# A change to a kernel

A Trainium2 kernel in raw Bass. Each change is traced through the code before it is run; then its result is given, and at the end why.

## The inputs

From the reference program:

~~~python
D_MODEL = 1024
BATCH = 1
SEQ = 256
DEPTH = 2
MEM_LEN = 256
MIX_WIDTH = D_MODEL
HG_WIDTH = MIX_WIDTH // 2
HG_HEADS = 4
HG_DK = HG_WIDTH // HG_HEADS
HG_DV = HG_WIDTH // HG_HEADS
HG_CHUNK = 64
ATT_WIDTH = MIX_WIDTH - HG_WIDTH
ATT_HEADS = 8
ATT_DH = ATT_WIDTH // ATT_HEADS
DILATED_PATTERNS = ((128, 1), (512, 4), (2048, 16))
ROPE_THETA = 10000.0
X_HEADS = 4
X_DH = D_MODEL // X_HEADS
N_GROUPS = 4
EXPERTS_PER_GROUP = 4
N_EXPERTS = N_GROUPS * EXPERTS_PER_GROUP
TOP_K_IN_GROUP = 2
EXPERT_FF = 512
NORM_EPS = 1e-6
IN_PROJ_WIDTH = 4 * HG_WIDTH + 3 * ATT_WIDTH
IN_SPLITS = (HG_WIDTH, 2 * HG_WIDTH, 3 * HG_WIDTH, 4 * HG_WIDTH,
             4 * HG_WIDTH + ATT_WIDTH, 4 * HG_WIDTH + 2 * ATT_WIDTH)
kernel_name = 'hybrid_hgrn2_dilated_attn_hmoe'
F32 = jnp.float32
_drawn_inputs = setup_inputs
def setup_inputs(seed: int = 0) -> dict:
    key = jax.random.key(seed)
    ks = jax.random.split(key, 24)
    def w(k, shape, fan_in):
        return jax.random.normal(k, shape, F32) * (fan_in ** -0.5)
    def gain(k, shape):
        return 1.0 + 0.02 * jax.random.normal(k, shape, F32)
    return {
        'x': jax.random.normal(ks[0], (BATCH, SEQ, D_MODEL), F32),
        'mem': jax.random.normal(ks[1], (BATCH, MEM_LEN, D_MODEL), F32),
        'positions': (jnp.arange(SEQ, dtype=jnp.int32)[None, :]
                      + jax.random.randint(ks[2], (BATCH, 1), 0, 4096, dtype=jnp.int32)),
        'norm_mix': gain(ks[3], (DEPTH, D_MODEL)),
        'w_in': w(ks[4], (DEPTH, D_MODEL, IN_PROJ_WIDTH), D_MODEL),
        'hg_lower_bounds': 1.0 + 0.1 * jax.random.normal(ks[5], (DEPTH, HG_WIDTH), F32),
        'hg_out_norm': gain(ks[6], (DEPTH, HG_WIDTH)),
        'w_out': w(ks[7], (DEPTH, MIX_WIDTH, D_MODEL), MIX_WIDTH),
        'norm_cross': gain(ks[8], (DEPTH, D_MODEL)),
        'norm_mem': gain(ks[9], (DEPTH, D_MODEL)),
        'wq_x': w(ks[10], (DEPTH, D_MODEL, D_MODEL), D_MODEL),
        'wkv_x': w(ks[11], (DEPTH, D_MODEL, 2 * D_MODEL), D_MODEL),
        'wo_x': w(ks[12], (DEPTH, D_MODEL, D_MODEL), D_MODEL),
        'norm_ffn': gain(ks[13], (DEPTH, D_MODEL)),
        'w_router_group': w(ks[14], (DEPTH, D_MODEL, N_GROUPS), D_MODEL),
        'w_router_expert': w(ks[15], (DEPTH, D_MODEL, N_EXPERTS), D_MODEL),
        'w_gate': w(ks[16], (DEPTH, N_EXPERTS, D_MODEL, EXPERT_FF), D_MODEL),
        'w_up': w(ks[17], (DEPTH, N_EXPERTS, D_MODEL, EXPERT_FF), D_MODEL),
        'w_down': w(ks[18], (DEPTH, N_EXPERTS, EXPERT_FF, D_MODEL), EXPERT_FF),
        'norm_final': gain(ks[19], (D_MODEL,)),
    }
def setup_inputs(seed=0):
    import zlib
    import numpy as np
    out = dict(_drawn_inputs(seed))
    spreads = {}
    factors = {'norm_cross': 4.041, 'norm_mem': 3.051, 'norm_final': 2.844}
    for name, (base, spread) in spreads.items():
        noise = np.random.default_rng([zlib.crc32(name.encode()), seed]).standard_normal(out[name].shape)
        drawn = base * np.exp(spread * noise) if base else spread * noise
        out[name] = __import__('jax').numpy.asarray(drawn.astype(out[name].dtype))
    for name, factor in factors.items():
        out[name] = (out[name] * factor).astype(out[name].dtype)
    return out
~~~

## The kernel

This version passes the check below. Parts that the changes do not touch are left out, as marked.

~~~python
# ... lines 1 to 3 stand in the diff
from concourse import mybir
P = 128
ALU = mybir.AluOpType
ACT = mybir.ActivationFunctionType
F32 = mybir.dt.float32
I32 = mybir.dt.int32
BF16 = mybir.dt.bfloat16
AX = mybir.AxisListType.X
D = 1024
C = D // P
T = 256
M = T // P
DEPTH = 2
HG_HEADS = 4
ATT_HEADS = 8
DH = 64
X_HEADS = 4
X_DH = D // X_HEADS
N_GROUPS = 4
N_EXPERTS = 16
FF = 512
W = 512
NEG = -1.0e30
EPS = 1e-6
# ... lines 28 to 37 stand in the diff
    jobs += [(f"{name}{k}", "A") for name in ("hf", "hq") for k in range(2)]
# ... lines 39 to 51 stand in the diff
    jobs += [(f"sx{g}{m}", "A") for g in range(2) for m in range(M)]
    jobs += [(f"pt0{jb}", "D") for jb in range(2)] + [("px0", "D"), ("px1", "A")]
# ... lines 54 to 57 left out
JOBS = job_list()
NAMES = [n for n, _ in JOBS]
NJ = len(JOBS)
# ... lines 61 to 66 stand in the diff
    order = []
    for layer in range(DEPTH):
# ... lines 69 to 71 left out
    places, at, tenants = {}, 0, {}
    for layer, key, slot in order:
        if slot is None:
            slot, at = at % SLOTS, at + 1
# ... lines 76 to 80 left out
SCORES = [(0, (0, 2, 4, 6)), (0, (1, 3, 5, 7)), (1, (0, 2)), (1, (1, 3)), (1, (4, 6)), (1, (5, 7))]
# ... lines 82 to 84 left out
DENSE_JOBS = 20
# ... lines 86 to 90 left out
        more = p + 1 < PAIRS
# ... lines 92 to 98 left out
    def __init__(self, eng, sem, base=0):
        self.eng, self.sem, self.base, self.n = eng, sem, base, 0
    def link(self, ins):
        self.n += 1
        ins.then_inc(self.sem, 1)
        self.eng.wait_ge(self.sem, self.base + self.n)
def trunk(nc, x_in, mem_in, pos_in, inv_in, gains_in, og_in, w_mix, w_router, w_experts, nf_in, out):
    ctx = ExitStack()
    with ctx:
        def sb(name, shape, dt=F32):
            return ctx.enter_context(nc.sbuf_tensor(name, shape, dt))
        def sem(name):
            return ctx.enter_context(nc.semaphore(name))
        ring = sb("ring", [P, SLOTS, 4096])
        x = sb("x", [P, M, D])
# ... lines 114 to 134 stand in the diff
        og = sb("og", [P, W])
        cosT = sb("cosT", [P, M, 32])
        sinT = sb("sinT", [P, M, 32])
        sm = sb("sm", [P, 112])
        wsm = sb("wsm", [P, 242])
        early = PT[:, 2, 6:8, :].rearrange("p a t -> p (a t)")
        gates = sb("gates", [P, M, N_EXPERTS])
        before = sb("before", [P, P], BF16)
# ... lines 143 to 153 left out
        ss = sm[:, 0:2]
        rstd = sm[:, 2:4]
# ... lines 156 to 162 stand in the diff
        expo = sm[:, 76:84]
        mss = sm[:, 84:86]
# ... lines 165 to 168 left out
        banks = [ctx.enter_context(nc.psum_tensor(f"bank{i}", [P, W], F32)) for i in range(8)]
        loaded = [sem(f"loaded{s}") for s in range(SLOTS + 1)]
        kv_loaded, kv_done, kv_emptied = sem("kv_loaded"), sem("kv_done"), sem("kv_emptied")
        router_loaded = sem("router_loaded")
        late_reset = sem("late_reset")
# ... lines 174 to 178 left out
        zeroed = sem("zeroed")
# ... lines 180 to 186 left out
        empt = {"A": sem("emptied_by_scalar"), "D": sem("emptied_by_vector")}
# ... lines 188 to 192 left out
        k_done = sem("k_done")
        tot_done = sem("tot_done")
        rot_done = sem("rot_done")
        gate_exp = sem("gate_exp")
# ... lines 197 to 202 stand in the diff
        y_done = sem("y_done")
# ... lines 204 to 230 left out
        r_loaded = [[sem(f"r_loaded{l}_{q}") for q in range(2)] for l in range(DEPTH)]
# ... lines 232 to 238 stand in the diff
            who = EMPTIER[name]
            eng.wait_ge(empt[who], L * EMPTIED[who] + NTH[name])
        def slot_view(slot):
            return ring[:, slot, :] if slot < SLOTS else late[:, 0:C * W]
        def unit(name, L=0):
            return slot_view(PLACES[L, name][0]).rearrange("p (c n) -> p c n", c=C)
# ... lines 245 to 250 stand in the diff
        off = 0
# ... lines 252 to 277 left out
        rank = PT[:, 1, 1, 0:32].rearrange("p (m n) -> p m n", m=M)
# ... lines 279 to 291 left out
        def either_way(eng, L, routed, dense, routed_first=None, routed_last=None, dense_first=None, dense_last=None):
# ... lines 293 to 310 left out
        def _(sp):
            for m in range(M):
                sp.dma_start(E[:, m * D:(m + 1) * D], mem_in[m * P:(m + 1) * P, :]).then_inc(mem_loaded[m], 16)
                if m == 0:
                    sp.dma_start(gains[:, :, 0:36], gains_in).then_inc(gains_loaded, 16)
            def wait_free(L, key):
# ... lines 317 to 323 stand in the diff
                    sp.wait_ge(slots_read, 3 * PAIRS * l + 3 * old[0] + old[1] // 2 + 1)
                elif UNITS.index(old) < KV_UNITS:
                    sp.wait_ge(kv_done, 2 * UNITS.index(old) + 2)
                else:
                    wait_job(sp, l, LAST_USE[old])
            for L in range(DEPTH):
                for u, name in enumerate(UNITS):
                    if L == 0 and u == 1:
                        with nc.allow_non_contiguous_dma(reason="small vectors, once"):
                            sp.dma_start(early[:, 0:M].bitcast(I32), pos_in.rearrange("(m p) -> p m", p=P)).then_inc(angles_loaded, 16)
# ... lines 334 to 339 left out
                    sp.dma_start(slot_view(slot), w_mix[L, u, :, :]).then_inc(loaded[slot], 16)
                for p in range(PAIRS):
                    for s in range(6):
                        wait_free(L, (p, s))
                        slot = PLACES[L, (p, s)][0]
                        sp.dma_start(slot_view(slot), w_experts[s // 2, N_EXPERTS * L + 2 * p + s % 2, :, :]).then_inc(loaded[slot], 16)
        @block.tensor
        def _(pe):
# ... lines 348 to 359 stand in the diff
                b = open_bank(L, name)
                for k, s in enumerate(src):
                    last = nc.tensor.transpose(b[:, k * P:(k + 1) * P], s, ident[:, :])
                close(last)
            def by_columns(src, m, c2):
                return [src[:, m, (4 * c2 + k) * P:(4 * c2 + k + 1) * P] for k in range(4)]
            def project(L, name, lhs, m, w):
                b = open_bank(L, name)
                for c in range(C):
                    last = nc.tensor.matmul(b[:, :], lhs[:, c, m * P:(m + 1) * P], w[:, c, :], start=(c == 0), stop=(c == C - 1))
                close(last)
# ... lines 371 to 386 left out
            def next_kv(j, b):
                pe.wait_ge(kv_loaded, 16 * (j // 2 + 1))
                kv_job(j, b, kv_unit, memT)
# ... lines 390 to 399 left out
            for L in range(DEPTH):
# ... lines 401 to 415 left out
                def rows_by(name):
                    wait_unit(L, name[:2])
                    project(L, name, hT, int(name[2]), unit(name[:2], L))
                rows_by("hi0")
                for j, (name, _) in enumerate(BETWEEN):
# ... lines 421 to 424 left out
                    for m in range(M):
                        if j >= 1:
                            pe.wait_ge(q_done, 16 * L + 2 * (j - 1) + m + 1)
                        if j >= 2:
                            pe.wait_ge(k_done, 14 * L + 2 * (j - 2) + m + 1)
                        b = open_bank(L, f"lev{j}_{m}")
                        for a in range(HG_HEADS):
# ... lines 432 to 438 stand in the diff
                        rr = rot[:, (2 * w + m) * W:(2 * w + m + 1) * W]
                        transposes(L, f"{name}{m}", [rr[:, k * P:(k + 1) * P] for k in range(4)])
                pe.wait_ge(q_done, 16 * L + 16)
                pe.wait_ge(k_done, 14 * L + 14)
                b = open_bank(L, "cross")
# ... lines 444 to 451 stand in the diff
                        r = 64 * (h % 2)
# ... lines 453 to 502 stand in the diff
                    for c2 in range(2):
                        transposes(L, f"t3_{m}{c2}", by_columns(xs, m, c2))
                    wait_emptied(pe, L, f"t3_{m}1")
                    if m == 0:
                        wait_unit(L, "q0")
# ... lines 508 to 530 left out
                def memory_values(g):
                    wait_emptied(pe, L, f"pt{g}1")
                    for h in (2 * g, 2 * g + 1):
                        b = open_bank(L, f"px{h}")
                        for half in range(2):
                            n = h * T + half * P
                            for jb in range(2):
# ... lines 538 to 550 stand in the diff
                memory_values(0)
                memory_weights(1)
# ... lines 553 to 568 stand in the diff
                    for c2 in range(2):
                        transposes(L, f"t5_{m}{c2}", by_columns(xs, m, c2))
                    wait_emptied(pe, L, f"t5_{m}1")
                    if m == 0:
                        pe.wait_ge(router_loaded, 16 * (L + 1))
# ... lines 574 to 580 left out
                for m in range(M):
                    last = nc.tensor.transpose(b[:, m * NR:(m + 1) * NR], early[0:NR, m * P:(m + 1) * P], ident[0:NR, 0:NR])
# ... lines 583 to 593 stand in the diff
                NE = N_EXPERTS
                nc.tensor.matmul(b[:, 0:NE], before[:, :], chosen[:, 0, :], start=True, stop=True)
# ... lines 596 to 708 left out
        def _(act):
# ... lines 710 to 730 left out
            def squares(count, ready=None):
                for m in range(M):
                    if ready:
                        wait_emptied(act, L, f"{ready}{m}")
# ... lines 735 to 741 stand in the diff
                    wait_job(act, L, name)
                    src = bank(name)[:, :] if view is None else view
                    nc.scalar.activation(dst, src, func, scale=scale).then_inc(empt["A"], 1)
                def halves(name):
                    return bank(name)[:, :].rearrange("p (a t) -> p a t", a=2)
# ... lines 747 to 755 left out
                def next_kv(j, b):
                    empty_kv(L + 1, j, b)
                    if j % 2 and j < 7:
                        load_kv((j + 1) // 2)
# ... lines 760 to 769 left out
                for k in range(2):
                    empty(f"hq{k}", Q[:, 2 * k:2 * k + 2, :], view=halves(f"hq{k}"))
# ... lines 772 to 804 stand in the diff
                act.wait_ge(hms_done, 2 * L + 2)
                for k in range(4):
                    empty(f"qx{k}", QxT[:, 2 * k:2 * k + 2, :], view=halves(f"qx{k}"))
                for g in range(2):
                    for m in range(M):
                        act.wait_ge(xmax_done, 4 * L + 2 * g + m + 1)
                        for i in range(2):
                            h = 2 * g + i
                            last = nc.scalar.activation(Px[:, m, h, :], bank(f"sx{g}{m}")[:, i * T:(i + 1) * T], ACT.Exp,
                                                        bias=xmx[:, m, h:h + 1], scale=X_DH ** -0.5, accum_out=xden[:, m, h:h + 1])
# ... lines 815 to 820 left out
                for m in range(M):
                    last = nc.scalar.activation(lexp[:, m, :], logits[:, m, 0:N_GROUPS], ACT.Exp, bias=ngmx[:, m:m + 1],
                                                accum_out=gsum[:, m:m + 1])
                last.then_inc(lexp_done, 1)
                act.wait_ge(lmax_done, 2 * L + 2)
                nc.scalar.activation(e2[:, :], e2[:, :], ACT.Exp).then_inc(lexp_done, 1)
                if L + 1 < DEPTH:
                    for i in range(ROUTER_KV):
                        next_kv(i, banks[(NAMES.index("rank") + 1 + i) % 8])
                def load_rows(p):
                    act.dma_start(rows[p % 2], by_slot[p * P:(p + 1) * P, :]).then_inc(r_loaded[L][p % 2], 16)
                def first_loads():
                    act.wait_ge(r_sent[L], 16 * 2 * M)
                    for p in (1, 2):
                        load_rows(p)
                def routed(p):
                    act.wait_ge(r_jobs[L], ROUTED[p, "gate"])
                    nc.scalar.activation(rexp, banks[2][:, :], ACT.Exp, scale=-1.0).then_inc(r_gexp[L], 1)
                    act.wait_ge(r_jobs[L], ROUTED[p, "weights"])
                    nc.scalar.activation(gatedT, banks[7][:, 0:M * P].rearrange("p (m t) -> p m t", m=M), ACT.Copy).then_inc(r_evac[L], 1)
# ... lines 841 to 850 left out
                def dense(p):
                    n4 = 4 * p + 4
                    for b2 in range(2):
                        for m in range(M):
                            act.wait_ge(d_jobs[L], DENSE_JOBS * p + 10 * b2 + m + 1)
                            act.wait_ge(d_act[L], n4 + 2 * b2)
                            nc.scalar.activation(gexp[:, m, :], banks[m][:, :], ACT.Exp, scale=-1.0).then_inc(d_gexp[L], 1)
# ... lines 858 to 861 left out
                def dense_last():
                    if L + 1 < DEPTH:
                        for j in range(ROUTER_KV, 8):
# ... lines 865 to 871 stand in the diff
            for m in range(M):
                act.wait_ge(fin_done, m + 1)
                act.dma_start(out[m * P:(m + 1) * P, :], xs[:, m, :]).then_inc(out_done, 16)
            act.wait_ge(out_done, 16 * M)
        @block.gpsimd
        def _(pool):
            chain = Chain(pool, pool_chain)
            link = chain.link
            nc.gpsimd.memset(sm[:, :], 0.0).then_inc(zeroed, 1)
            pool.wait_ge(zeroed, 1)
            nc.gpsimd.iota(PT[:, 0, 0, :].bitcast(I32), pattern=[[1, P]], base=P, channel_multiplier=-1)
            nc.gpsimd.iota(PT[:, 1, 0, :].bitcast(I32), pattern=[[1, P]], base=0, channel_multiplier=0)
            nc.gpsimd.iota(PT[:, 1, 1, :].bitcast(I32), pattern=[[0, P]], base=0, channel_multiplier=1).then_inc(iota_done, 1)
# ... lines 885 to 888 left out
            nc.gpsimd.memset(ident[:, :], 0.0).then_inc(ident_done, 1)
# ... lines 890 to 898 stand in the diff
            for m in range(M):
# ... lines 900 to 906 left out
            for L in range(DEPTH):
# ... lines 908 to 936 left out
                with pool.If(fullest <= CAP):
                    pool.wait_ge(rows_zeroed, 16)
                    pool.wait_ge(r_slots[L], 1)
                    for m in range(M):
                        for k in range(2):
                            nc.gpsimd.indirect_dma_start(out=by_slot, out_offset=bass.IndirectOffsetOnAxis(ap=sloti[:, 2 * m + k:2 * m + k + 1], axis=0),
# ... lines 943 to 950 stand in the diff
        @block.vector
        def _(dve):
# ... lines 953 to 1005 left out
            ge, le, m4, m16 = (PT[:, 2, k, :] for k in range(1, 5))
# ... lines 1007 to 1011 left out
            link(V.tensor_scalar(m16, tmp, 0.0, None, ALU.is_equal))
# ... lines 1013 to 1025 stand in the diff
                link(V.tensor_scalar(tmp, fi, j, None, ALU.logical_shift_right))
                link(V.tensor_scalar(lev[:, j + 1, :], tmp, 1.0, None, ALU.is_equal))
# ... lines 1028 to 1044 left out
            for L in range(DEPTH):
                def emptied(ins):
                    ins.then_inc(empt["D"], 1)
                def rows_T(t, m, g0):
                    for c2 in range(2):
                        wait_job(dve, L, f"{t}_{m}{c2}")
                        emptied(V.tensor_tensor(hT[:, 4 * c2:4 * c2 + 4, m * P:(m + 1) * P],
                                                bank(f"{t}_{m}{c2}")[:, :].rearrange("p (c t) -> p c t", c=4),
                                                gains[:, L, g0 + 4 * c2:g0 + 4 * c2 + 4].unsqueeze(2).to_broadcast([P, 4, P]), ALU.mult))
# ... lines 1054 to 1080 left out
                def gate(m):
                    dve.wait_ge(gate_exp, 2 * L + m + 1)
                    g = gg[:, m, :]
                    link(V.tensor_scalar(g, g, 1.0, None, ALU.add))
                    link(V.reciprocal(g, g))
                    link(V.tensor_tensor(g, bank(f"hg{m}")[:, :], g, ALU.mult))
                    emptied(V.tensor_tensor(g, g, og[:, :], ALU.mult))
                dve.wait_ge(tot_done, 6 * L + 6)
                tj = [F] + tots
# ... lines 1090 to 1097 stand in the diff
                        dve.wait_ge(late_reset, L)
                    for m in range(M):
                        wait_job(dve, L, f"lev{j}_{m}")
# ... lines 1101 to 1105 left out
                        else:
                            h = 1 << (j - 1)
                            qv = Qm.rearrange("p a (b u i) -> p a b u i", u=2, i=h)[:, :, :, 1, :]
                            tv = tj[j - 1][:, :, m * (P // h):(m + 1) * (P // h)].rearrange("p a (b u) -> p a b u", u=2)[:, :, :, 0]
# ... lines 1110 to 1160 stand in the diff
                            wait_job(dve, L, f"{t}{n}{m}")
# ... lines 1162 to 1345 left out
    at = {"hq": (w_in, 0), "hf": (w_in, 1), "hi": (w_in, 2), "hg": (w_in, 3), "aq": (w_in, 4), "ak": (w_in, 5), "av": (w_in, 6),
          "k0": (wkv, 0), "k1": (wkv, 1), "v0": (wkv, 2), "v1": (wkv, 3), "o0": (w_out, 0), "o1": (w_out, 1),
          "q0": (wq, 0), "q1": (wq, 1), "p0": (wo, 0), "p1": (wo, 1)}
# ... lines 1349 to 1373 left out
~~~

## The check

Each version is built for the chip and then run in the instruction-level simulator with its race detector on. The run must end, and the outputs must be finite and agree with the reference within bounds. A version can fail by a data race, a semaphore race, a deadlock, NaN or inf, wrong values, a read of memory that it has not written, or a refusal by the build. The simulator fills memory that was never written with NaN and refuses most reads of bytes that still belong to an earlier tile.

## Change 1, to the kernel above

~~~diff
--- before.py
+++ after.py
@@ -1,3 +1,4 @@
+import math
 from contextlib import ExitStack
 import numpy as np
 import concourse.bass as bass
@@ -28,10 +29,10 @@
 ROPE_THETA = 10000.0
 SLOTS = 6
 LATE = SLOTS
-UNITS = ["k0", "k1", "v0", "v1", "hf", "hq", "hi", "aq", "ak", "av", "hg", "o0", "o1", "q0", "q1", "p0", "p1"]
+UNITS = ["k0", "k1", "v0", "v1", "hf", "hq", "hi", "aq", "ak", "hg", "av", "o0", "o1", "q0", "q1", "p0", "p1"]
 KV_UNITS = 4
 PAIRS = N_EXPERTS // 2
-BETWEEN = [("hi1", "A"), ("aq0", "D"), ("aq1", "D"), ("ak0", "D"), ("ak1", "D"), ("av0", "A"), ("av1", "A"), ("hg0", "D")]
+BETWEEN = [("hi1", "A"), ("aq0", "D"), ("aq1", "D"), ("ak0", "D"), ("ak1", "D"), ("hg0", "D"), ("hg1", "D"), ("av0", "A")]
 def job_list():
     quarters = [(m, c) for m in range(M) for c in range(2)]
     jobs = [(f"t1_{m}{c}", "D") for m, c in quarters]
@@ -39,13 +40,12 @@
     jobs += [("hi0", "A")]
     for j, (name, who) in enumerate(BETWEEN):
         jobs += [(name, who)] + [(f"lev{j}_{m}", "D") for m in range(M)]
-    jobs += [("hg1", "D")] + [(f"{name}{m}", "A") for name in ("qT", "kT") for m in range(M)]
+    jobs += [("av1", "A")] + [(f"{name}{m}", "A") for name in ("qT", "kT") for m in range(M)]
     jobs += [("cross", "D")]
-    jobs += [(f"s{k}", "D") for k in range(6)]
     jobs += [(f"hp{m}", "D") for m in range(M)]
-    jobs += [(f"et{k}", "D") for k in range(6)]
-    jobs += [(f"ap{m}{g}", "D") for m, g in quarters]
-    jobs += [(f"t2_{m}{c}", "A") for m, c in quarters]
+    jobs += [("s0", "D"), ("s1", "D"), ("s2", "D"), ("t2_0", "A"), ("s3", "D"), ("s4", "D"), ("t2_1", "A"), ("s5", "D")]
+    jobs += [(f"et{k}", "DA"[k % 2]) for k in range(6)]
+    jobs += [("ap0", "D"), ("ap1", "A")]
     jobs += [(f"wo{n}{m}", "D") for m in range(M) for n in range(2)]
     jobs += [(f"t3_{m}{c}", "D") for m, c in quarters]
     jobs += [(f"qx{k}", "A") for k in range(4)]
@@ -61,6 +61,21 @@
 EMPTIER = dict(JOBS)
 NTH = {n: sum(w == EMPTIER[n] for _, w in JOBS[:i + 1]) for i, (n, _) in enumerate(JOBS)}
 EMPTIED = {w: sum(x == w for _, x in JOBS) for w in "AD"}
+OPENED_AT = {"wo00": "et0", "wo10": "et0", "wo01": "et2", "wo11": "et2", "ox00": "px2", "ox10": "ox00", "ox01": "ox00", "ox11": "ox00"}
+def bank_plan(more):
+    bank_of, before, free, begun = {}, {}, [(i, None) for i in range(8)], set()
+    def begin(name):
+        begun.add(name)
+        bank_of[name], before[name] = free.pop(0)
+    for name in NAMES + more:
+        for early, at in OPENED_AT.items():
+            if at == name:
+                begin(early)
+        if name not in begun:
+            begin(name)
+        free.append((bank_of[name], name))
+    return bank_of, before
+BANK, BANK_BEFORE = bank_plan(["router_kv0", "router_kv1"])
 LAST_USE = {"hf": "hf1", "hq": "hq1", "hi": "hi1", "aq": "aq1", "ak": "ak1", "av": "av1", "hg": "hg1",
             "o0": "wo01", "o1": "wo11", "q0": "qx1", "q1": "qx3", "p0": "ox01", "p1": "ox11"}
 def unit_places():
@@ -114,21 +129,22 @@
         xs = sb("xs", [P, M, D])
         hT = sb("hT", [P, C, T])
         memT = sb("memT", [P, C, T])
-        late = sb("late", [P, 3 * M * W + M * ATT_HEADS * (DH + 1)])
+        late = sb("late", [P, 4 * M * W])
         hi = late[:, 0:M * W].rearrange("p (m n) -> p m n", m=M)
         gg = late[:, M * W:2 * M * W].rearrange("p (m n) -> p m n", m=M)
         rot = sb("rot", [P, 4 * W])
-        vaug = late[:, 3 * M * W:].rearrange("p (m h d) -> p m h d", m=M, h=ATT_HEADS)
+        av = late[:, 3 * M * W:].rearrange("p (m n) -> p m n", m=M)
         work = sb("work", [P, 4, HG_HEADS * T])
         S = late[:, 2 * M * W:3 * M * W].rearrange("p (m a t) -> p m a t", m=M, a=HG_HEADS)
         PT = sb("PT", [P, 3, ATT_HEADS, P])
         S01 = PT[:, 2, 0:HG_HEADS, :]
+        PT0 = PT[:, 0:2, :, :].rearrange("p a (h m) t -> p (a h) m t", m=M)
+        PT1 = PT[:, 2, :, :]
         KT = sb("KT", [P, 8, T])
         Vx = sb("Vx", [P, M, D])
         lev = sb("lev", [P, 8, P])
         bias0 = sb("bias0", [P, P])
         bias10 = sb("bias10", [P, P])
-        cnt = sb("cnt", [P, 2, P])
         ident = sb("ident", [P, P])
         columns = sb("columns", [P, P], BF16)
         gains = sb("gains", [P, DEPTH, 40])
@@ -156,7 +172,7 @@
         hss = sm[:, 4:12].rearrange("p (m h) -> p m h", m=M)
         hrs = sm[:, 12:20].rearrange("p (m h) -> p m h", m=M)
         nmx = sm[:, 20:36]
-        rden = sm[:, 36:52].rearrange("p (m h) -> p m h", m=M)
+        den = sm[:, 36:52]
         xmx = sm[:, 52:60].rearrange("p (m h) -> p m h", m=M)
         xden = sm[:, 60:68].rearrange("p (m h) -> p m h", m=M)
         xrd = sm[:, 68:76].rearrange("p (m h) -> p m h", m=M)
@@ -197,6 +213,7 @@
         memg_done = sem("memg_done")
         max_done = sem("max_done")
         e_done = sem("e_done")
+        shares_done = sem("shares_done")
         hsq_done = sem("hsq_done")
         hms_done = sem("hms_done")
         hrs_done = sem("hrs_done")
@@ -232,7 +249,7 @@
         dve_chain, pool_chain, act_chain = sem("dve_chain"), sem("pool_chain"), sem("act_chain")
         fin_done, out_done = sem("fin_done"), sem("out_done")
         def bank(name):
-            return banks[NAMES.index(name) % 8]
+            return banks[BANK[name]]
         def wait_job(eng, L, name):
             eng.wait_ge(job_done, L * NJ + NAMES.index(name) + 1)
         def wait_emptied(eng, L, name):
@@ -245,6 +262,9 @@
         def wait_loaded(eng, L, key):
             slot, nth, _ = PLACES[L, key]
             eng.wait_ge(loaded[slot], 16 * nth)
+        def shares_to(k):
+            h0 = 4 * (k if k < 2 else k // 4)
+            return PT1[:, h0:h0 + 4, :] if k in (3, 5) else PT0[:, h0:h0 + 4, 0 if k < 2 else 1, :]
         router = og[:, 0:C * (N_GROUPS + N_EXPERTS)].rearrange("p (c n) -> p c n", c=C)
         kv_unit = late[:, 0:C * W].rearrange("p (c n) -> p c n", c=C)
         tots = []
@@ -317,7 +337,7 @@
                 slot, _, had = PLACES[L, key]
                 if had is None:
                     if slot == LATE:
-                        sp.wait_ge(y_done, 4 * L + 4)
+                        wait_job(sp, L, "ap1")
                     return
                 l, old = had
                 if isinstance(old, tuple):
@@ -348,12 +368,11 @@
             def wait_unit(L, name):
                 wait_loaded(pe, L, name)
             def open_bank(L, name):
-                i = NAMES.index(name)
-                if i >= 8:
-                    wait_emptied(pe, L, NAMES[i - 8])
+                if BANK_BEFORE[name]:
+                    wait_emptied(pe, L, BANK_BEFORE[name])
                 else:
-                    pe.wait_ge(kv_emptied, 8 * L + 8 if L else i + 1)
-                return banks[i % 8]
+                    pe.wait_ge(kv_emptied, 8 * L + 8 if L else BANK[name] + 1)
+                return banks[BANK[name]]
             def close(ins):
                 ins.then_inc(job_done, 1)
             def transposes(L, name, src, rows=P):
@@ -432,7 +451,7 @@
                             last = nc.tensor.matmul(b[:, a * P:(a + 1) * P], K[:, a, m * P:(m + 1) * P],
                                                     Q[:, a, m * P:(m + 1) * P], start=True, stop=True)
                         close(last)
-                rows_by("hg1")
+                rows_by("av1")
                 for w, name in enumerate(("qT", "kT")):
                     for m in range(M):
                         pe.wait_ge(rot_done, 4 * L + 2 * w + m + 1)
@@ -444,8 +463,20 @@
                 for a in range(HG_HEADS):
                     last = nc.tensor.matmul(b[:, a * P:(a + 1) * P], K[:, a, 0:P], Q[:, a, P:T], start=True, stop=True)
                 close(last)
-                wait_emptied(pe, L, "kT1")
-                for k, (m, heads) in enumerate(SCORES):
+                wait_emptied(pe, L, "lev7_1")
+                wait_emptied(pe, L, "hi1")
+                for m in range(M):
+                    if m:
+                        wait_emptied(pe, L, "cross")
+                    b = open_bank(L, f"hp{m}")
+                    for a in range(HG_HEADS):
+                        o = b[:, a * P:(a + 1) * P]
+                        last = nc.tensor.matmul(o, S[:, m, a, :], hi[:, m, a * P:(a + 1) * P], start=True, stop=(m == 0))
+                        if m:
+                            last = nc.tensor.matmul(o, S01[:, a, :], hi[:, 0, a * P:(a + 1) * P], start=False, stop=True)
+                    close(last)
+                def scores(k):
+                    m, heads = SCORES[k]
                     n = (m + 1) * P
                     b = open_bank(L, f"s{k}")
                     for i, h in enumerate(heads):
@@ -453,50 +484,70 @@
                         last = nc.tensor.matmul(b[:, i * n:(i + 1) * n], attT[r:r + 64, h // 2, m * P:(m + 1) * P],
                                                 attT[r:r + 64, 4 + h // 2, 0:n], start=True, stop=True)
                     close(last)
-                wait_emptied(pe, L, "cross")
-                wait_emptied(pe, L, "hi1")
-                for m in range(M):
-                    b = open_bank(L, f"hp{m}")
-                    for a in range(HG_HEADS):
-                        o = b[:, a * P:(a + 1) * P]
-                        last = nc.tensor.matmul(o, S[:, m, a, :], hi[:, m, a * P:(a + 1) * P], start=True, stop=(m == 0))
-                        if m:
-                            last = nc.tensor.matmul(o, S01[:, a, :], hi[:, 0, a * P:(a + 1) * P], start=False, stop=True)
-                    close(last)
-                for k in range(6):
-                    if k == 0:
-                        pe.wait_ge(e_done, 6 * L + 2)
-                    if k == 2:
-                        pe.wait_ge(e_done, 6 * L + 6)
+                def gated_T(m):
+                    pe.wait_ge(y_done, 2 * L + m + 1)
+                    transposes(L, f"t2_{m}", [gg[:, m, k * P:(k + 1) * P] for k in range(4)])
+                def shares_T(k):
+                    pe.wait_ge(shares_done, 6 * L + (2, 2, 4, 4, 6, 6)[k])
                     if k < 2:
                         src = [E[:, (4 * k + i) * P:(4 * k + i + 1) * P] for i in range(4)]
                     else:
-                        jb, h0 = (k - 2) // 2, 4 * (k % 2)
+                        jb, h0 = k % 2, 4 * (k // 4)
                         src = [E[:, D + (h0 + i) * T + jb * P:D + (h0 + i) * T + (jb + 1) * P] for i in range(4)]
                     transposes(L, f"et{k}", src)
+                def values(g):
+                    b = open_bank(L, f"ap{g}")
+                    for c in range(2):
+                        for u in range(2):
+                            h = 4 * g + 2 * c + u
+                            nc.tensor.matmul(b[DH * u:DH * (u + 1), c * T:(c + 1) * T], av[:, 0, h * DH:(h + 1) * DH],
+                                             PT0[:, h, :, :].rearrange("p m t -> p (m t)"), start=True, stop=False)
+                        for u in range(2):
+                            h = 4 * g + 2 * c + u
+                            last = nc.tensor.matmul(b[DH * u:DH * (u + 1), c * T + P:(c + 1) * T], av[:, 1, h * DH:(h + 1) * DH],
+                                                    PT1[:, h, :], start=False, stop=True)
+                    close(last)
+                held = {}
+                def rows_out(name, n, m, chunks):
+                    w = unit(f"{name[0]}{n}", L)
+                    for c in chunks:
+                        last = nc.tensor.matmul(held[name[1:], n, m][:, :], hT[:, c, m * P:(m + 1) * P], w[:, c, :], start=(c == 0), stop=(c == C - 1))
+                    return last
+                def first_half(name, n, m):
+                    if m == 0:
+                        wait_unit(L, f"{name[0]}{n}")
+                    held[name[1:], n, m] = open_bank(L, f"{name[1:]}{n}{m}")
+                    rows_out(name, n, m, range(4))
+                outputs = [(n, m) for m in range(M) for n in range(2)]
+                wait_emptied(pe, L, "kT1")
+                for k in range(3):
+                    scores(k)
+                gated_T(0)
+                for k in range(3, 5):
+                    scores(k)
+                gated_T(1)
+                scores(5)
+                for m in range(M):
+                    wait_emptied(pe, L, f"t2_{m}")
+                    for n in range(2):
+                        first_half("owo", n, m)
+                    for k in (range(2), range(2, 6))[m]:
+                        shares_T(k)
                 wait_emptied(pe, L, "av1")
-                if L:
-                    pe.wait_ge(late_reset, L)
-                for m in range(M):
-                    for g in range(2):
-                        wait_emptied(pe, L, f"et{g}" if m == 0 else f"et{4 + g}")
-                        b = open_bank(L, f"ap{m}{g}")
-                        for i in range(4):
-                            h = 4 * g + i
-                            o = b[:, i * P:i * P + DH + 1]
-                            last = nc.tensor.matmul(o, PT[:, 2 * m, h, :], vaug[:, m, h, :], start=True, stop=(m == 0))
-                            if m:
-                                last = nc.tensor.matmul(o, PT[:, 1, h, :], vaug[:, 0, h, :], start=False, stop=True)
-                        close(last)
-                for m in range(M):
-                    pe.wait_ge(y_done, 4 * L + 2 + m + 1)
-                    for c2 in range(2):
-                        transposes(L, f"t2_{m}{c2}", by_columns(xs, m, c2))
-                for m in range(M):
-                    wait_emptied(pe, L, f"t2_{m}1")
-                    for n in range(2):
-                        wait_unit(L, f"o{n}")
-                        project(L, f"wo{n}{m}", hT, m, unit(f"o{n}", L))
+                for g in range(2):
+                    wait_emptied(pe, L, f"et{4 * g}")
+                    wait_emptied(pe, L, f"et{(3, 5)[g]}")
+                    if g == 0:
+                        wait_emptied(pe, L, "et2")
+                    values(g)
+                for i, (n, m) in enumerate(outputs):
+                    if i == 0:
+                        wait_emptied(pe, L, "ap0")
+                        rows_out("owo", n, m, range(4, 6))
+                        wait_emptied(pe, L, "ap1")
+                        close(rows_out("owo", n, m, range(6, C)))
+                    else:
+                        close(rows_out("owo", n, m, range(4, C)))
                 w = unit("q0", L)
                 for m in range(M):
                     pe.wait_ge(normed, 6 * L + 2 + m + 1)
@@ -538,13 +589,6 @@
                                 last = nc.tensor.matmul(b[:, half * T:(half + 1) * T], Vx[:, jb, n:n + P],
                                                         PTx[:, jb, h, :, :].rearrange("p m t -> p (m t)"), start=(jb == 0), stop=(jb == 1))
                         close(last)
-                ox_bank = {}
-                def rows_out(n, m, chunks):
-                    w = unit(f"p{n}", L)
-                    for c in chunks:
-                        last = nc.tensor.matmul(ox_bank[n, m][:, :], hT[:, c, m * P:(m + 1) * P], w[:, c, :], start=(c == 0), stop=(c == C - 1))
-                    return last
-                outputs = [(n, m) for m in range(M) for n in range(2)]
                 memory_scores(0)
                 memory_scores(1)
                 memory_weights(0)
@@ -553,16 +597,13 @@
                 wait_emptied(pe, L, "px0")
                 wait_emptied(pe, L, "px1")
                 for i, (n, m) in enumerate(outputs):
-                    if m == 0:
-                        wait_unit(L, f"p{n}")
-                    ox_bank[n, m] = open_bank(L, f"ox{n}{m}")
-                    rows_out(n, m, range(4))
+                    first_half("pox", n, m)
                     if i == 0:
                         memory_values(1)
                 wait_emptied(pe, L, "px2")
                 wait_emptied(pe, L, "px3")
                 for n, m in outputs:
-                    close(rows_out(n, m, range(4, C)))
+                    close(rows_out("pox", n, m, range(4, C)))
                 NR = N_GROUPS + N_EXPERTS
                 for m in range(M):
                     pe.wait_ge(normed, 6 * L + 4 + m + 1)
@@ -583,11 +624,11 @@
                 close(last)
                 def router_kv(i):
                     if L + 1 < DEPTH:
-                        n = NAMES.index("rank") + 1 + i
-                        wait_emptied(pe, L, NAMES[n - 8])
+                        name = f"router_kv{i}"
+                        wait_emptied(pe, L, BANK_BEFORE[name])
                         if i == 0:
                             pe.wait_ge(memg_done, 1)
-                        next_kv(i, banks[n % 8])
+                        next_kv(i, banks[BANK[name]])
                 router_kv(0)
                 pe.wait_ge(chosen_done, L + 1)
                 b = open_bank(L, "rank")
@@ -735,7 +776,7 @@
                     nc.scalar.activation(sq, x[:, m, :], ACT.Square, accum_out=ss[:, m:m + 1]).then_inc(sq_done, 1)
                     act.wait_ge(sq_done, count + m + 1)
             for L in range(DEPTH):
-                act.wait_ge(y_done, 4 * L)
+                act.wait_ge(y_done, 2 * L)
                 with nc.allow_non_contiguous_dma(reason="one row to all partitions"):
                     act.dma_start(og[:, :], og_in[L:L + 1, :].rearrange("l n -> (l n)").partition_broadcast(P)).then_inc(og_loaded, 16)
                 def empty(name, dst, func=ACT.Copy, scale=1.0, view=None):
@@ -772,33 +813,32 @@
                 for m in range(M):
                     empty(f"hi{m}", hi[:, m, :])
                 for m in range(M):
-                    empty(f"av{m}", vaug[:, m, :, 0:DH], view=bank(f"av{m}")[:, :].rearrange("p (h d) -> p h d", d=DH))
-                for m in range(M):
                     wait_job(act, L, f"hg{m}")
                     nc.scalar.activation(gg[:, m, :], bank(f"hg{m}")[:, :], ACT.Exp, scale=-1.0).then_inc(gate_exp, 1)
+                for m in range(M):
+                    empty(f"av{m}", av[:, m, :])
                 for w, name in enumerate(("qT", "kT")):
                     for m in range(M):
                         empty(f"{name}{m}", attT[:, 4 * w:4 * w + 4, m * P:(m + 1) * P], scale=(DH ** -0.5 if w == 0 else 1.0),
                               view=bank(f"{name}{m}")[:, :].rearrange("p (g t) -> p g t", t=P))
+                for m in range(M):
+                    wait_job(act, L, f"hp{m}")
+                    nc.scalar.activation(rot[:, m * W:(m + 1) * W], bank(f"hp{m}")[:, :], ACT.Square).then_inc(hsq_done, 1)
+                for m in range(M):
+                    empty(f"t2_{m}", hT[:, 0:4, m * P:(m + 1) * P], view=bank(f"t2_{m}")[:, :].rearrange("p (c t) -> p c t", c=4))
+                act.dma_start(og[:, 0:C * (N_GROUPS + N_EXPERTS)], w_router[L, :, :]).then_inc(router_loaded, 16)
                 at = 0
                 for k, (m, heads) in enumerate(SCORES):
                     act.wait_ge(max_done, 6 * L + k + 1)
                     n = (m + 1) * P
                     for h in heads:
                         e = E[:, m * D + h * n:m * D + (h + 1) * n]
-                        last = nc.scalar.activation(e, e, ACT.Exp, bias=nmx[:, at:at + 1])
+                        last = nc.scalar.activation(e, e, ACT.Exp, bias=nmx[:, at:at + 1], accum_out=den[:, at:at + 1])
                         at += 1
                     last.then_inc(e_done, 1)
-                for m in range(M):
-                    wait_job(act, L, f"hp{m}")
-                    nc.scalar.activation(rot[:, m * W:(m + 1) * W], bank(f"hp{m}")[:, :], ACT.Square).then_inc(hsq_done, 1)
-                def rows_T(t):
-                    for m in range(M):
-                        for c2 in range(2):
-                            empty(f"{t}_{m}{c2}", hT[:, 4 * c2:4 * c2 + 4, m * P:(m + 1) * P],
-                                  view=bank(f"{t}_{m}{c2}")[:, :].rearrange("p (c t) -> p c t", c=4))
-                rows_T("t2")
-                act.dma_start(og[:, 0:C * (N_GROUPS + N_EXPERTS)], w_router[L, :, :]).then_inc(router_loaded, 16)
+                for k in (1, 3, 5):
+                    empty(f"et{k}", shares_to(k), view=bank(f"et{k}")[:, :].rearrange("p (h t) -> p h t", t=P))
+                empty("ap1", hT[:, 6:8, :], view=halves("ap1"))
                 if L + 1 < DEPTH:
                     load_kv(0)
                 squares(6 * L + 2, "wo1")
@@ -865,7 +905,7 @@
                             next_kv(j, banks[j])
                 either_way(act, L, routed, dense, first_loads, None, None, dense_last)
             act.wait_ge(x_done, DEPTH)
-            act.wait_ge(y_done, 4 * DEPTH)
+            act.wait_ge(y_done, 2 * DEPTH)
             with nc.allow_non_contiguous_dma(reason="one row to all partitions"):
                 act.dma_start(Vx[:, 0, :], nf_in.partition_broadcast(P)).then_inc(nf_loaded, 16)
             squares(6 * DEPTH)
@@ -890,9 +930,8 @@
             pool.wait_ge(ident_done, 1)
             nc.gpsimd.affine_select(out=ident[:, :], in_=ident[:, :], compare_op=ALU.not_equal, fill=1.0, base=0,
                                     pattern=[[-1, P]], channel_multiplier=1).then_inc(ident_done, 1)
-            nc.gpsimd.memset(S[:, :, :, :], 0.0)
             nc.gpsimd.memset(pad8[:, :, :], NEG)
-            nc.gpsimd.memset(vaug[:, :, :, :], 1.0).then_inc(zeroed, 1)
+            nc.gpsimd.memset(S[:, :, :, :], 0.0).then_inc(zeroed, 1)
             def root(dst, src, n, width):
                 link(nc.gpsimd.tensor_scalar(dst, src, 1.0 / n, EPS, ALU.mult, ALU.add))
                 return nc.gpsimd.tensor_tensor(dst, dst, expo[:, 0:width], ALU.pow)
@@ -943,8 +982,7 @@
                                                          in_=xs[:, m, :], in_offset=None).then_inc(r_sent[L], 16)
                 if L + 1 < DEPTH:
                     pool.wait_ge(kv_done, 8 * L + 16)
-                    nc.gpsimd.memset(S[:, :, :, :], 0.0)
-                    nc.gpsimd.memset(vaug[:, :, :, DH:DH + 1], 1.0).then_inc(late_reset, 1)
+                    nc.gpsimd.memset(S[:, :, :, :], 0.0).then_inc(late_reset, 1)
             for m in range(M):
                 pool.wait_ge(sq_done, 6 * DEPTH + m + 1)
                 root(rstd[:, m:m + 1], ss[:, m:m + 1], D, 1).then_inc(rstd_done, 1)
@@ -1013,13 +1051,17 @@
             V.tensor_scalar(before[:, :], dif, float(P), None, ALU.is_gt)
             V.memset(ones[:, :], 1.0)
             V.tensor_scalar(base16, io16, float(CAP), None, ALU.mult)
-            V.tensor_scalar(bias0[:, :], le, 1.0, -NEG, ALU.subtract, ALU.mult)
-            link(V.tensor_tensor(bias10[:, :], ge, m4, ALU.max))
-            link(V.tensor_scalar(bias10[:, :], bias10[:, :], 1.0, -NEG, ALU.subtract, ALU.mult))
-            link(V.tensor_tensor(m4, m4, m16, ALU.add))
-            link(V.tensor_tensor(cnt[:, 1, :], le, m4, ALU.add))
-            link(V.tensor_scalar(m4, m4, 1.0, None, ALU.add))
-            link(V.tensor_tensor(cnt[:, 0, :], ge, m4, ALU.mult))
+            LN2, LN1_5 = math.log(2.0), math.log(1.5)
+            lnc, far = PT[:, 2, 5, :], PT[:, 2, 0, :]
+            link(V.tensor_scalar(lnc, m4, LN2, None, ALU.mult))
+            link(V.scalar_tensor_tensor(lnc, m16, LN1_5, lnc, ALU.mult, ALU.add))
+            link(V.tensor_scalar(bias0[:, :], le, 1.0, -NEG, ALU.subtract, ALU.mult))
+            link(V.tensor_tensor(bias0[:, :], bias0[:, :], lnc, ALU.add))
+            link(V.tensor_scalar(bias10[:, :], m4, 1.0, -NEG, ALU.subtract, ALU.mult))
+            link(V.scalar_tensor_tensor(bias10[:, :], m16, LN2, bias10[:, :], ALU.mult, ALU.add))
+            link(V.tensor_tensor(far, lnc, bias10[:, :], ALU.subtract))
+            link(V.tensor_tensor(far, far, ge, ALU.mult))
+            link(V.tensor_tensor(bias10[:, :], bias10[:, :], far, ALU.add))
             link(V.tensor_tensor(fi, fi, pi, ALU.bitwise_xor))
             V.tensor_scalar(lev[:, 0, :], dif, float(P), None, ALU.is_equal)
             for j in range(7):
@@ -1090,8 +1132,8 @@
                 for j, (name, _) in enumerate(BETWEEN):
                     if name[:2] in ("aq", "ak"):
                         rotate(("aq", "ak").index(name[:2]), int(name[2]))
-                    elif name == "hg0":
-                        gate(0)
+                    elif name[:2] == "hg":
+                        gate(int(name[2]))
                     if L == 0 and j == 0:
                         dve.wait_ge(rows_zeroed, 16)
                     if L and j == 0:
@@ -1110,51 +1152,51 @@
                             V.tensor_tensor(qv, qv, tv.unsqueeze(3).to_broadcast([P, HG_HEADS, P // (2 * h), h]), ALU.mult)\
                              .then_inc(q_done, 1)
                         dve.wait_ge(q_done, 16 * L + 2 * j + m + 1)
-                gate(1)
                 wait_job(dve, L, "cross")
                 emptied(V.tensor_copy(S01[:, :, :], bank("cross")[:, :].rearrange("p (a t) -> p a t", t=P)))
-                at = 0
-                dve.wait_ge(k_done, 14 * L + 14)
-                for k, (m, heads) in enumerate(SCORES):
-                    wait_job(dve, L, f"s{k}")
+                for m in range(M):
+                    dve.wait_ge(hsq_done, 2 * L + m + 1)
+                    V.tensor_reduce(hss[:, m, :], rot[:, m * W:(m + 1) * W].rearrange("p (h v) -> p h v", v=P), AX, ALU.add).then_inc(hms_done, 1)
+                    emptied(V.tensor_tensor(gg[:, m, :], bank(f"hp{m}")[:, :], gg[:, m, :], ALU.mult))
+                for m in range(M):
+                    wait_emptied(dve, L, f"hp{m}")
+                    dve.wait_ge(hrs_done, 2 * L + m + 1)
+                    yh = gg[:, m, :].rearrange("p (h v) -> p h v", v=P)
+                    V.tensor_tensor(yh, yh, hrs[:, m, :].unsqueeze(2).to_broadcast([P, HG_HEADS, P]), ALU.mult).then_inc(y_done, 1)
+                def score_part(k):
+                    m, heads = SCORES[k]
                     n, nh, h0 = (m + 1) * P, len(heads), heads[0]
                     eh = E[:, m * D:m * D + ATT_HEADS * n].rearrange("p (g u n) -> p g u n", u=2, n=n)
-                    e = eh[:, h0 // 2:h0 // 2 + nh, h0 % 2, :]
+                    at = sum(len(heads) for _, heads in SCORES[:k])
+                    return eh[:, h0 // 2:h0 // 2 + nh, h0 % 2, :], at, n, nh
+                def score_max(k):
+                    wait_job(dve, L, f"s{k}")
+                    e, at, n, nh = score_part(k)
                     src = bank(f"s{k}")[:, :].rearrange("p (g n) -> p g n", n=n)
-                    if m:
+                    if SCORES[k][0]:
                         V.tensor_tensor(e[:, :, 0:P], src[:, :, 0:P], bias10[:, :].unsqueeze(1).to_broadcast([P, nh, P]), ALU.add)
                     last = V.tensor_tensor(e[:, :, n - P:n], src[:, :, n - P:n], bias0[:, :].unsqueeze(1).to_broadcast([P, nh, P]), ALU.add)
                     emptied(last)
                     wait_emptied(dve, L, f"s{k}")
                     V.tensor_reduce(nmx[:, at:at + nh], e, AX, ALU.max, negate=True).then_inc(max_done, 1)
-                    at += nh
-                for m in range(M):
-                    dve.wait_ge(hsq_done, 2 * L + m + 1)
-                    V.tensor_reduce(hss[:, m, :], rot[:, m * W:(m + 1) * W].rearrange("p (h v) -> p h v", v=P), AX, ALU.add).then_inc(hms_done, 1)
-                wait_job(dve, L, "s5")
-                for m in range(M):
-                    y = xs[:, m, 0:W]
-                    emptied(V.tensor_tensor(y, bank(f"hp{m}")[:, :], gg[:, m, :], ALU.mult))
-                    wait_emptied(dve, L, f"hp{m}")
-                    dve.wait_ge(hrs_done, 2 * L + m + 1)
-                    yh = y.rearrange("p (h v) -> p h v", v=P)
-                    V.tensor_tensor(yh, yh, hrs[:, m, :].unsqueeze(2).to_broadcast([P, HG_HEADS, P]), ALU.mult).then_inc(y_done, 1)
+                def score_share(k):
+                    dve.wait_ge(e_done, 6 * L + k + 1)
+                    e, at, n, nh = score_part(k)
+                    rd = den[:, at:at + nh]
+                    link(V.reciprocal(rd, rd))
+                    V.tensor_tensor(e, e, rd.unsqueeze(2).to_broadcast([P, nh, n]), ALU.mult).then_inc(shares_done, 1)
+                dve.wait_ge(k_done, 14 * L + 14)
                 for k in range(6):
+                    score_max(k)
+                    if k >= 2:
+                        score_share(k - 2)
+                for k in range(4, 6):
+                    score_share(k)
+                for k in (0, 2, 4):
                     wait_job(dve, L, f"et{k}")
-                    blk = 0 if k < 2 else 1 + (k - 2) // 2
-                    c = cnt[:, 1 if blk == 1 else 0, :]
-                    emptied(V.tensor_tensor(PT[:, blk, 4 * (k % 2):4 * (k % 2) + 4, :], bank(f"et{k}")[:, :].rearrange("p (h t) -> p h t", t=P),
-                                            c.unsqueeze(1).to_broadcast([P, 4, P]), ALU.mult))
-                for m in range(M):
-                    for g in range(2):
-                        wait_job(dve, L, f"ap{m}{g}")
-                        o = bank(f"ap{m}{g}")[:, :].rearrange("p (h n) -> p h n", n=P)
-                        rd = rden[:, m, 4 * g:4 * g + 4]
-                        link(V.reciprocal(rd.unsqueeze(2), o[:, :, DH:DH + 1]))
-                        y = xs[:, m, W + g * 256:W + (g + 1) * 256].rearrange("p (h d) -> p h d", d=DH)
-                        emptied(V.tensor_tensor(y, o[:, :, 0:DH], rd.unsqueeze(2).to_broadcast([P, 4, DH]), ALU.mult))
-                    wait_emptied(dve, L, f"ap{m}1")
-                    V.tensor_copy(sm[:, 104:105], sm[:, 105:106]).then_inc(y_done, 1)
+                    emptied(V.tensor_copy(shares_to(k), bank(f"et{k}")[:, :].rearrange("p (h t) -> p h t", t=P)))
+                wait_job(dve, L, "ap0")
+                emptied(V.tensor_copy(hT[:, 4:6, :], bank("ap0")[:, :].rearrange("p (a t) -> p a t", t=T)))
                 def add_rows(t, k, t_next, g0):
                     for m in range(M):
                         for n in range(2):
~~~

### Trace

1. Hunks in order.
 - `import math`. UNITS swaps `hg` and `av`. BETWEEN becomes hi1, aq0, aq1, ak0, ak1, hg0, hg1, av0.
 - job_list: av1 follows the levels; hp precedes scores; t2 shrinks to two jobs (A); et alternates D/A; ap0 is D, ap1 is A.
 - `bank_plan` with OPENED_AT replaces index mod 8 as the bank rule; it fills BANK and BANK_BEFORE.
 - `late` becomes 4*M*W with `av`; new views PT0 and PT1; `cnt` goes; `rden` becomes `den`; `shares_done` is new.
 - `bank`, `open_bank` and PE `router_kv` use the plan; the LATE slot waits on ap1.
 - PE: hp earlier, scores, gated transposes, transposed attention values, halved output projection.
 - ACT: gate exps before av, `accum_out` into `den`, copies of et1/3/5 and ap1, y_done thresholds 2*L.
 - Pool: vaug memsets go. DVE: log-count biases, normalised shares, new order.

2. Does PE close jobs in NAMES order? hi0, the eight between-jobs with levels, av1, qT/kT, cross, hp0, hp1, s0 s1 s2 t2_0 s3 s4 t2_1 s5, et0..et5, ap0, ap1, then wo00 wo10 wo01 wo11. `outputs` gives (0,0),(1,0),(0,1),(1,1), the same order. ACT empties av0 av1 qT kT t2_0 t2_1 et1 et3 et5 ap1; DVE empties cross hp0 hp1 s0..s5 et0 et2 et4 ap0. Both follow NTH.

3. Do the new biases mean the old counts? For the far block the old count is `le + m4 + m16` with keys on partitions, so with queries on partitions it is ge + m4 + m16. Where ge=0: `(m4-1)*1e30 + m16*LN2` gives -1e30, 0 or ln 2. Where ge=1, `far` replaces it by lnc, which is 0, ln 2 or ln 3. At m4=0, -1e30 + 1e30 cancels exactly. The diagonal block is the causal mask plus lnc. The counts agree.

4. Shares: SCORES has 4+4+2+2+2+2 = 16 heads, and `den` has 16 columns. DVE waits on e_done 6L+k+1, links the reciprocal, then scales E. PE thresholds (2,2,4,4,6,6) match: et0 and et1 need s0,s1; et2 and et3 need s2,s3 (heads 0-3); et4 and et5 need s4,s5 (heads 4-7). `shares_to` sends 0,1 to PT0[...,0], 2 and 4 to PT0[...,1], 3 and 5 to PT1. S01 overlaps PT1 heads 0-3, but et3 is a later PE job than hp1, its reader.

5. Values: output partitions 64u..64u+63 are two quadrants each. `start=True` for u=1 clears other quadrants than u=0, and the `start=False` matmuls land on columns whose bits were just set. c=1 then clears bits over the bank, but c=0 is complete and the Trainium skill's PSUM page says only bits, not data, are cleared. Head 4g+2c+u lands in chunk 4+2g+c, partition 64u+d, the right w_out row. g=1 also reads et1, covered by the wait on et5, since ACT empties et1 first.

6. Could the new order deadlock? Before et0 the free list holds banks 1,2,3,4,5,6,7,0 (s0,s1,s2,t2_0,s3,s4,t2_1,s5). wo00 takes 1, wo10 takes 2, et0 3, et1 4, wo01 5, wo11 6, et2 7, et3 0, et4 3 after et0, et5 4 after et1, ap0 7, ap1 0. DVE stops at score_share(0) until ACT passes t2_1; PE reaches t2_1 with only y_done, kT1, cross and hp0 in the way, all earlier. et4 waits on et0, which DVE copies after shares that need no later PE job. There is no cycle here. SP's placement of the LATE unit is left out; the wait on ap1 would hurt if an `o` unit sat there.

7. `late`: is it safe to refill? ap1's job count follows PE reads of hi, S, gg and av. ACT's `load_kv(0)` comes after `empty("ap1", ...)`, so it is ordered as well. `zeroed` still counts two. og is rewritten after t2_1, hence after gate(1).

8. Continue the plan past wo. The free list after wo11 is 3,4,7,0,1,2,5,6. t3 takes 3,4,7,0; qx 1,2,5,6; sx 3,4,7,0. With the PE order of the memory part: pt00 1, pt01 2, px0 5, px1 6, pt10 3, pt11 4, ox00 7, px2 0, px3 1, ox10 2, ox01 5, ox11 6. Afterwards the list is 3,4,0,1,7,2,5,6, and t5 takes 3,4,0,1. Each predecessor is emptied in time.

9. Does every user of a bank use the plan? PE now writes the next layer's first kv jobs with `next_kv(i, banks[BANK[name]])`. ACT empties those jobs with `next_kv(i, banks[(NAMES.index("rank") + 1 + i) % 8])`, a printed line that no hunk alters. The two agreed while both were index mod 8. Indices now: et0 is 49, ap1 56, wo 57-60, t3 61-64, qx 65-68, sx 69-72, pt and px 73-80, ox 81-84, t5 85-88. The router's names are left out; the printed PE code transposes `early[0:NR]`, itself the result of an earlier job, which suggests two jobs before rank, so rank is 91. ACT then reads bank 92 % 8 = 4, and bank 5 for i=1.

10. On the plan, the two router jobs take 7 and 2, rank 5, router_kv0 6, router_kv1 3. PE writes banks 6 and 3; ACT reads 4 and 5. For other router counts x (0, 1, 3) ACT's first two banks are 2+x and 3+x: (2,3), (3,4), (5,6), against the plan's (2,5), (5,6), (3,4). None agrees for both. ROUTER_KV's value is left out; the two extra plan names imply 2.

11. What does ACT read there? Bank 4 holds t5_01's transposes and bank 5 holds the rank job, both written and finite. ACT's empty_kv is left out but takes the bank as argument, and the matching kv wait is satisfied by PE's job. So part of layer 1's memory keys is copied from unrelated data, and kv_emptied still counts, so nothing hangs. Could it be flagged first as a race? Bank 4's PE write is long complete; rank is written before router_kv1 in PE order as the printed part shows it, and DVE only reads it. A clash with DVE's read of bank 5, or with a later PE write, is possible, but the waits are left out.

12. Weighing: attention, gating, halved projections and buffer reuse trace through. The stale bank expression on ACT is met on every schedule: layer 1 cross-attention uses wrong keys, finite throughout. A race on bank 5 is only possible. The forecast is wrong values.

Verdict before the run: it gives wrong values (chance of passing: 5 in 100).

### Result

The version failed with a data race.

~~~text
PsumBankConflict: PSUM bank conflict (core 0): Activation READ(bank5) and the earlier DVE READ(bank5) both use PSUM bank 5, partitions 0-31, and nothing orders them: the earlier instruction is DVE instruction #258 and engine Activation is only synchronized with DVE instructions through #252.
Prior Instruction I-7366 : DVE TensorTensor out=[dt.float32@PT_set+1152:[[3072, 128], [1, 32]]] in=[dt.float32@bank5_set:[[512, 128], [1, 32]], dt.float32@wsm_set+224:[[242, 128], [0, 2], [1, 16]]] op=AluOpType.add  update:S[emptied_by_vector]++1
Current Instruction I-5902 : ACT Activation wait:S[kv_done]>=10 out=[dt.float32@KT_set+512:[[2048, 128], [1, 512]]] in=[dt.float32@bank5_set:[[512, 128], [1, 512]], 0, 1, 0] func=ActivationFunctionType.Copy  update:S[kv_emptied]++1
  Fi
~~~

## Trying a fix

Steps 9 and 10 found it. The Activation read of bank5 at kv_done>=10, into KT_set+512, is ACT's router_kv1; DVE #258 reads rank there, and PE wrote router_kv1 into bank 3. ACT's unaltered expression must take its bank from the plan.

~~~diff
--- before.py
+++ after.py
@@ -867,5 +867,5 @@
                 if L + 1 < DEPTH:
                     for i in range(ROUTER_KV):
-                        next_kv(i, banks[(NAMES.index("rank") + 1 + i) % 8])
+                        next_kv(i, banks[BANK[f"router_kv{i}"]])
                 def load_rows(p):
                     act.dma_start(rows[p % 2], by_slot[p * P:(p + 1) * P, :]).then_inc(r_loaded[L][p % 2], 16)
~~~

ACT now empties the same banks that PE fills, 6 and 3 by the plan, so rank's bank 5 is left to DVE and kv_done covers each read. The patch adds no wait and no space. The risk lies in the left-out expert code, whose first writes to fixed banks may rely on waits suited to the old places. A second fault there is possible; a pass is the likelier end. Chance of passing: 69 in 100.

The patched version passed the check.

The run confirms that reading the planned banks clears the conflict and that outputs agree; the patched version was not run on a chip. It cures the fault, with no added wait and nothing of the change given up. The forecast's risk about fixed banks in the expert code was a guess at left-out lines, and this check met no such fault. The printed lines show no second place with the old rule.

## Why change 1 failed

The rule that decides the case is on the Trainium skill's PSUM page: two engines must not access one bank and quadrant at the same time, reads included. Before the change PE and ACT both counted banks as index modulo 8, so ACT read the bank PE had just filled and `kv_done` ordered it. On a chip, overlapping reads raise `PSUM_COLLISION` and mostly return wrong data; without overlap ACT would still copy unrelated data as keys.

The trace in hindsight. Steps 9 and 10 hold. The weighing in step 11 went wrong: "rank is written before router_kv1 in PE order as the printed part shows it, and DVE only reads it" counts a mere read as a reason against a race. The clash with that read was then named as possible, and step 12 set it aside as "only possible".

The printed code pointed to the race, though `empty_kv` and some of PE's lines after rank are left out. The job ACT waits for is opened after `wait_emptied(pe, L, BANK_BEFORE[name])`. Step 8's list gives `t5_00` as the predecessor for bank 3, a job emptied before rank, so that wait does not order ACT after DVE's read. Step 12 ranked final values above a conflict that the race detector meets first. Wrong keys would follow as well, but no run shows them. The patched version changes only the line that step 9 names, and it passes.

To carry over. When a bank-numbering rule changes, check every engine that computes a bank itself; a reader left on the old rule takes data that is not its own, and it can also meet another engine's unordered read of the same PSUM bank and quadrant, which is a conflict even though neither writes.
